# A change to a kernel

A Trainium2 kernel in raw Bass. Each change is traced through the code before it is run; then its result is given, and at the end why.

## The inputs

From the reference program:

~~~python
D_MODEL = 1024
BATCH = 1
SEQ = 1024
DEPTH = 2
DEC_BATCH = 8
DEC_SEQ = 4
PAST_LEN = 1024
PAGE_SIZE = 128
N_MIXERS = 2
N_SWA_LAYERS = (DEPTH + 1) // 2
N_MLA_LAYERS = DEPTH // 2
SWA_HEADS = 16
SWA_KV_HEADS = 4
SWA_GROUP = SWA_HEADS // SWA_KV_HEADS
SWA_HEAD_DIM = 64
WINDOW = 128
SWA_BLOCK = WINDOW
MLA_HEADS = 16
MLA_Q_LORA = 384
MLA_KV_LORA = 256
MLA_NOPE = 64
MLA_ROPE = 32
MLA_V = 64
MLA_Q_BLOCK = 128
ROPE_THETA = 10000.0
N_GROUPS = 8
EXPERTS_PER_GROUP = 8
N_EXPERTS = N_GROUPS * EXPERTS_PER_GROUP
TOP_K = 2
D_EXPERT = 256
MOE_BLOCK = 128
RMS_EPS = 1e-6
NEG_INF = -1e30
kernel_name = 'hybrid_swa_mla_hmoe_step'
~~~

The reference program's inputs, by name, type and shape:

~~~text
x_prompt: float32 [1, 1024, 1024]
x_sample: float32 [8, 4, 1024]
cache_swa_k: float32 [1, 8, 128, 4, 64]
cache_swa_v: float32 [1, 8, 128, 4, 64]
cache_mla_latent: float32 [1, 80, 128, 256]
cache_mla_krope: float32 [1, 80, 128, 32]
page_table: int32 [8, 8]
norm_attn: float32 [2, 1024]
norm_ffn: float32 [2, 1024]
norm_final: float32 [1024]
swa_w_qkv: float32 [1, 1024, 1536]
swa_b_qkv: float32 [1, 1536]
swa_sinks: float32 [1, 16]
swa_w_o: float32 [1, 1024, 1024]
swa_b_o: float32 [1, 1024]
mla_w_dqkv: float32 [1, 1024, 672]
mla_norm_q: float32 [1, 384]
mla_norm_kv: float32 [1, 256]
mla_w_uq: float32 [1, 384, 1536]
mla_w_uk: float32 [1, 256, 16, 64]
mla_w_uv: float32 [1, 256, 16, 64]
mla_w_o: float32 [1, 1024, 1024]
moe_w_group: float32 [2, 1024, 8]
moe_b_group: float32 [2, 8]
moe_w_expert: float32 [2, 1024, 64]
moe_b_expert: float32 [2, 64]
moe_w_gate: float32 [2, 64, 1024, 256]
moe_w_up: float32 [2, 64, 1024, 256]
moe_w_down: float32 [2, 64, 256, 1024]
~~~

## The kernel

This version passes the check below. Parts that the changes do not touch are left out, as marked.

~~~python
from contextlib import ExitStack
import numpy as np
import concourse.bass as bass
from concourse import mybir
F32 = mybir.dt.float32
I32 = mybir.dt.int32
ACT = mybir.ActivationFunctionType
ALU = mybir.AluOpType
AX = mybir.AxisListType
P = 128
D = 1024
SEQ = 1024
NB = 8
NT = 4
NS = NB * NT
PT = SEQ // P
TILES = PT + 1
ROWS = TILES * P
KC = D // P
HEADS = 16
KVH = 4
GRP = HEADS // KVH
HD = 64
# ... lines 24 to 28 left out
NOPE = 64
ROPE = 32
QD = NOPE + ROPE
# ... lines 32 to 55 left out
    first = np.where(ok & (k >= WIN), -dist, NEG)
    sb = np.zeros((P, WIN + NT))
# ... lines 58 to 62 left out
    causal = np.where(np.arange(P)[None, :] <= q, 0.0, NEG)
# ... lines 64 to 87 left out
def over_tiles(eng, body):
    body(0, 0, False)
    body(1, 1, False)
    with eng.Fori(2, PT - 1, 2) as t:
        body(t, 0, False)
        body(t + 1, 1, False)
    body(PT, 0, True)
def nth(t, s):
    return (t - s + 2) * 8
def wait_if(eng, sem, n):
    if not isinstance(n, int) or n > 0:
        eng.wait_ge(sem, n)
# ... lines 100 to 102 left out
class Chain:
    def __init__(self, eng, sem, per_tile=0):
        self.eng, self.sem, self.per_tile, self.base, self.n = eng, sem, per_tile, 0, 0
    def tile(self, t):
        self.base, self.n = t * self.per_tile, 0
    def link(self, ins):
        self.n += 1
        ins.then_inc(self.sem, 1)
        self.eng.wait_ge(self.sem, self.base + self.n)
# ... lines 112 to 115 left out
class Phase:
# ... lines 117 to 123 left out
    def sb(self, name, shape, dt=F32):
        return self.stack.enter_context(self.nc.sbuf_tensor(self.tag + name, shape, dt))
    def ps(self, name, shape, dt=F32):
        return self.stack.enter_context(self.nc.psum_tensor(self.tag + name, shape, dt))
    def sem(self, name):
        self.taken.append(self.nc.alloc_semaphore(self.tag + name))
        return self.taken[-1]
    def sems(self, name, n):
        return [self.sem(f"{name}{i}") for i in range(n)]
# ... lines 133 to 158 left out
    ident = cst["ident"]
    PAIRS = HEADS // 2
# ... lines 161 to 165 left out
        bias = c.sb("bias", [P, QKV])
# ... lines 167 to 170 left out
        ps_t = c.ps("ps_t", [P, D])
        ps_q = c.ps("ps_q", [P, 2, 512])
        ps_s = c.ps("ps_s", [P, 2, 2, 2 * WIN])
        ps_p = c.ps("ps_p", [P, 4, P])
        ps_o = c.ps("ps_o", [P, HEADS // 2, HD])
# ... lines 176 to 185 left out
            qT = c.sb("qT", [P, KC, P])
            kT = c.sb("kT", [P, 2, KVH, P])
            s = c.sb("s", [P, 2, 2, 2 * WIN])
            p = c.sb("p", [P, 2, 2, 2 * WIN])
            pT = c.sb("pT", [P, 2, 4, P])
            nm, den, tmp, esink = (c.sb(n, [P, HEADS]) for n in ("nm", "den", "tmp", "esink"))
            w_in, small_in = c.sems("w_in", 3), c.sem("small_in")
            x_in = c.sems("x_in", 2)
# ... lines 194 to 197 left out
            s_made, s_done, p_done = c.sem("s_made"), c.sem("s_done"), c.sem("p_done")
            pT_made, pT_done, o_made, o_done = (c.sem(n) for n in ("pT_made", "pT_done", "o_made", "o_done"))
            es_in, es_done = c.sem("es_in"), c.sem("es_done")
            chain, kv_out = c.sem("chain"), c.sem("kv_out")
# ... lines 202 to 251 left out
                    def exps(i):
                        n = PAIRS * t + i
                        eng.wait_ge(s_done, n + 1)
                        wait_if(eng, pT_made, n - 1)
                        if i % 4 == 0:
                            wait_if(eng, o_done, 2 * t + i // 4 - 1)
                        for j in range(2):
                            hh = head(i, j)
                            ins = eng.activation(p[:, i % 2, j, :], s[:, i % 2, j, :], ACT.Exp,
                                                 bias=nm[:, hh:hh + 1], accum_out=den[:, hh:hh + 1])
                            ins.then_inc(p_done, 1)
# ... lines 263 to 386 left out
                    def scores(i):
                        wait_if(eng, s_done, PAIRS * t + i - 1)
                        g = i // 2
                        a = HD * (i % 2)
                        for j in range(2):
                            for b, which in enumerate((1 - sl, sl)):
                                ins = eng.matmul(ps_s[:, i % 2, j, WIN * b:WIN * b + WIN], qT[a:a + HD, 2 * g + j, :],
                                                 kT[a:a + HD, which, g, :], start=True, stop=True)
                        ins.then_inc(s_made, 1)
                    def turn(i):
                        n = PAIRS * t + i
                        eng.wait_ge(p_done, 2 * n + 2)
                        wait_if(eng, pT_done, n)
                        for j in range(2):
                            for b in range(2):
                                ins = eng.transpose(ps_p[:, 2 * j + b, :], p[:, i % 2, j, WIN * b:WIN * b + WIN], ident[:])
                        ins.then_inc(pT_made, 1)
# ... lines 404 to 432 left out
def swa_sample_attention(nc, io, dram, cst, o_all, stack, q, kv, sink, ps_t, ps_q, ps_s, ps_p, ps_o):
    ident = cst["ident"]
    NK = WIN + NT
    with ExitStack() as inner:
# ... lines 437 to 440 left out
        bias = c.sb("bias", [P, NK])
        sinkr = c.sb("sinkr", [P, 1])
        qs = c.sb("qs", [HD, NB, KVH, 32])
        kT = c.sb("kT", [HD, NB, KVH, NK])
        s = c.sb("s", [P, NB, NK])
        nm, den, es, rden = (c.sb(n, [P, NB]) for n in ("nm", "den", "es", "rden"))
        pT = c.sb("pT", [P, NB, P])
        pnT = c.sb("pnT", [NT, NB, P])
        o = c.sb("o", [P, NB, HD])
        cache_in, vn_in, sink_in, outs, o_out, o_in = (c.sem(n) for n in ("cache_in", "vn_in", "sink_in", "outs", "o_out", "o_in"))
        cleared, turned, copied, q_made, q_done, made, done = (c.sem(n) for n in ("cleared", "turned", "copied", "q_made", "q_done", "made", "done"))
        s_made, s_added, chain, exped = c.sem("s_made"), c.sem("s_added"), c.sem("chain"), c.sem("exped")
# ... lines 453 to 534 left out
        def _(eng):
# ... lines 536 to 569 left out
            for b in range(NB):
                for g in range(KVH):
                    r = slice(32 * g, 32 * g + 32)
# ... lines 573 to 579 stand in the diff
        c = Phase(nc, stack, f"c{layer}_")
# ... lines 581 to 583 left out
        b_out = c.sb("b_out", [P, D])
# ... lines 585 to 602 stand in the diff
        block = stack.enter_context(nc.Block())
# ... lines 604 to 626 stand in the diff
            eng.dma_start(wr[:, :, NG:], io["moe_w_expert"][layer].rearrange("(p c) n -> p c n", c=KC)).then_inc(small_in, 16)
            eng.dma_start(gain[:], io["norm_ffn"][layer:layer + 1, :].partition_broadcast(P)).then_inc(small_in, 16)
            eng.dma_start(b_r[:, 0:NG], io["moe_b_group"][layer:layer + 1, :].partition_broadcast(P)).then_inc(small_in, 16)
            eng.dma_start(b_r[:, NG:], io["moe_b_expert"][layer:layer + 1, :].partition_broadcast(P)).then_inc(small_in, 16)
            if layer == 0:
                eng.dma_start(b_out[:], b_o.partition_broadcast(P)).then_inc(small_in, 16)
            def oT_out(t):
                eng.wait_ge(oT_made, t + 1)
                eng.copy(oT[:], ps_t[:].rearrange("p (c j) -> p c j", c=KC)).then_inc(oT_done, 1)
# ... lines 636 to 646 stand in the diff
                wait_if(eng, sq_done, t)
                eng.activation(junk[:], x1[:, sl, :], ACT.Square, accum_out=ss[:, sl, :]).then_inc(sq_done, 1)
                eng.wait_ge(ms_done, t + 1)
# ... lines 650 to 656 stand in the diff
                eng.wait_ge(h_out[sl], nth(PT - sl, sl) if sl == 0 else nth(PT - 1, 1))
        @block.gpsimd
        def _(eng):
            if layer == 0:
                eng.wait_ge(small_in, 96)
# ... lines 662 to 668 stand in the diff
            eng.wait_ge(small_in, 96 if layer == 0 else 80)
            def logits(t):
                eng.wait_ge(r_made, t + 1)
                eng.tensor_tensor(lg[:, t, :], ps_r[:, 0:NG + NE], b_r[:], ALU.add).then_inc(r_done, 1)
            def body(t, sl, last):
                ch.tile(t)
                if layer == 0:
# ... lines 676 to 682 stand in the diff
                eng.tensor_tensor(x1[:, sl, :], ps_y[:].rearrange("p a b -> p (a b)"), x[:, sl, :], ALU.add).then_inc(x1_done, 1)
                eng.wait_ge(sq_done, t + 1)
# ... lines 685 to 706 stand in the diff
                wait_if(eng, hT_done, t)
                for k in range(KC):
                    ins = eng.transpose(ps_h[:, P * k:P * k + P], h[:, sl, P * k:P * k + P], ident[:])
                ins.then_inc(hT_made, 1)
            def route(t):
                eng.wait_ge(hT_done, t + 1)
                wait_if(eng, r_done, t)
# ... lines 714 to 739 stand in the diff
    ident = cst["ident"]
    with ExitStack() as stack:
        c = Phase(nc, stack, f"m{layer}_")
# ... lines 743 to 757 left out
        ps_y = c.ps("ps_y", [P, 2, 512])
# ... lines 759 to 779 left out
        with ExitStack() as inner:
# ... lines 781 to 805 left out
                r.sem(n) for n in ("chain", "exp_in", "exp_done", "oh_in", "cum_made", "tbl_in", "tbl_made"))
# ... lines 807 to 820 left out
            def _(eng):
                eng.wait_ge(oh_in, 1)
                for n, (a, b) in enumerate(((0, 5), (5, T + 1))):
                    width = (b - a) * NE
# ... lines 825 to 941 left out
        with ExitStack() as inner:
# ... lines 943 to 1069 left out
            def _(eng):
                def turn(k):
                    eng.wait_ge(xg_in[k % 3], 16 * (k // 3) + 16)
                    if k:
                        eng.wait_ge(xT_done, k)
                    for i in range(KC):
                        ins = eng.transpose(ps_x[:, P * i:P * i + P], xg[:, k % 3, P * i:P * i + P], ident[:])
                    ins.then_inc(xT_made, 1)
# ... lines 1078 to 1121 left out
                for first, end in ((0, EARLY), (EARLY, EPAIRS)):
# ... lines 1123 to 1127 left out
                    for k in range(first, end):
# ... lines 1129 to 1137 left out
                        if k + 1 < end:
                            turn(k + 1)
                        if k > first:
# ... lines 1141 to 1147 stand in the diff
        w = c.sb("w", [P, KC, DQ])
        wq = c.sb("wq", [P, 3, HEADS * QD])
# ... lines 1150 to 1163 left out
        t4 = c.sb("t4", [P, 4, HEADS, ROPE // 2])
        q = c.sb("q", [P, HEADS, QD])
        qT = c.sb("qT", [QD, HEADS, P])
        ps_t = c.ps("ps_t", [P, D])
# ... lines 1168 to 1174 stand in the diff
         cT_made, cT_done, q_made, q_done, qr_done, qT_made, qT_done, chain) = (c.sem(n) for n in (
             "x2_done", "sq_done", "ms_done", "rms_done", "h_done", "hT_made", "hT_done", "a_made", "a_done", "sq2_done", "ms2_done",
             "rms2_done", "c_done", "cT_made", "cT_done", "q_made", "q_done", "qr_done", "qT_made", "qT_done", "chain"))
# ... lines 1178 to 1180 left out
        def _(eng):
            ys = dram["expert_rows"].rearrange("(t p k) d -> t p k d", p=P, k=2)
            def load(t, sl):
                eng.dma_start(x[:, sl, :], rows("x_ffn")[t]).then_inc(x_in[sl], 16)
                eng.dma_start(yr[:, sl], ys[t]).then_inc(x_in[sl], 16)
            load(0, 0)
            for k in range(KC):
                eng.dma_start(w[:, k, :], io["mla_w_dqkv"][0].rearrange("(p c) n -> p c n", c=KC)[:, k, :]).then_inc(w_in, 16)
# ... lines 1189 to 1194 stand in the diff
                eng.wait_ge(h_done, t - 1)
# ... lines 1196 to 1201 stand in the diff
            rot = io["o_mla_krope_prompt"][0, 0].rearrange("(t p) d -> t p d", p=P)
            def body(t, sl, last):
                eng.wait_ge(c_done, t + 1)
                if last:
                    eng.dma_start(io["o_mla_latent_sample"][0].rearrange("b t d -> (b t) d"), ckv[0:NS, sl, :]).then_inc(c_out[sl], 16)
                    eng.dma_start(io["o_mla_krope_sample"][0].rearrange("b t d -> (b t) d"), kr[0:NS, sl, :]).then_inc(c_out[sl], 16)
                else:
                    eng.dma_start(lat[t], ckv[:, sl, :]).then_inc(c_out[sl], 16)
                    eng.dma_start(rot[t], kr[:, sl, :]).then_inc(c_out[sl], 16)
# ... lines 1211 to 1274 left out
        def _(eng):
            NORM, LATE, ROT = 2, 4 + 6, 6
# ... lines 1277 to 1305 left out
            PER = LATE + NORM + ROT
# ... lines 1307 to 1331 left out
        def _(eng):
# ... lines 1333 to 1380 left out
                        eng.wait_ge(hT_done, t + 2)
                    q_turn(t - 1)
# ... lines 1383 to 1499 stand in the diff
                for n in range(2):
                    for k in range(2):
# ... lines 1502 to 1563 stand in the diff
    with ExitStack() as stack:
# ... lines 1565 to 1578 left out
        causal = c.sb("causal", [R, NT])
        p = c.sb("p", [R, SEQ + NT])
        sn = c.sb("sn", [R, NT])
        nm, den, rden = (c.sb(n, [R, 3]) for n in ("nm", "den", "rden"))
        pT = c.sb("pT", [P, PAGES, R])
        pnT = c.sb("pnT", [NT, R])
        ol = c.sb("ol", [R, KVL])
        olT = c.sb("olT", [P, 2, HEADS, NB, NT])
        ps_a = c.ps("ps_a", [P, D])
        ps_s = c.ps("ps_s", [P, SEQ])
        ps_n = c.ps("ps_n", [P, 512])
        ps_p = c.ps("ps_p", [P, 512])
        ps_o = c.ps("ps_o", [P, 512])
        ps_u = c.ps("ps_u", [P, 512])
        table_in, small_in, page_in = c.sem("table_in"), c.sem("small_in"), c.sems("page_in", 3)
# ... lines 1594 to 1611 left out
        def _(eng):
# ... lines 1613 to 1625 left out
            for b in range(NB):
# ... lines 1627 to 1632 left out
                eng.activation(p[:, 0:SEQ], ps_s[0:R, :], ACT.Exp, bias=nm[:, 2:3], scale=SC, accum_out=den[:, 0:1]).then_inc(p_done, 1)
                eng.activation(p[:, SEQ:], sn[:], ACT.Exp, bias=nm[:, 2:3], scale=SC, accum_out=den[:, 1:2]).then_inc(p_done, 1)
# ... lines 1635 to 1641 stand in the diff
                eng.wait_ge(wT_made, r + 1)
                eng.tensor_copy(w_ukT[:, 4 * r:4 * r + 4].rearrange("p h c j -> p (h c j)"), ps_a[0:NOPE, :]).then_inc(wT_done, 1)
# ... lines 1644 to 1649 left out
            for b in range(NB):
# ... lines 1651 to 1667 left out
                eng.wait_ge(o_made, b + 1)
                eng.tensor_scalar(ol[:], ps_o[0:R, 0:KVL], rden[:, 1:2], None, ALU.mult).then_inc(o_done, 1)
                eng.wait_ge(oT_made, b + 1)
# ... lines 1671 to 1677 stand in the diff
            for r in range(4):
# ... lines 1679 to 1703 left out
            for b in range(NB):
# ... lines 1705 to 1735 left out
                ins.then_inc(o_made, 1)
                eng.wait_ge(o_done, b + 1)
                for k in range(2):
# ... lines 1739 to 1748 stand in the diff
        c = Phase(nc, stack, "f_")
# ... lines 1750 to 1755 left out
        small_in, chain = c.sem("small_in"), c.sem("chain")
        x_in, stored = c.sems("x_in", 2), c.sems("stored", 2)
        x3_done, sq_done, ms_done, rms_done, y_done = (c.sem(n) for n in ("x3_done", "sq_done", "ms_done", "rms_done", "y_done"))
# ... lines 1759 to 1764 left out
            def body(t, sl, last):
                wait_if(eng, y_done, t - 1)
                eng.dma_start(x[:, sl, :], rows[t]).then_inc(x_in[sl], 16)
                eng.dma_start(yr[:, sl], ys[t]).then_inc(x_in[sl], 16)
# ... lines 1769 to 1772 left out
            def body(t, sl, last):
                eng.wait_ge(x3_done, t + 1)
                wait_if(eng, sq_done, t)
                eng.activation(junk[:], x[:, sl, :], ACT.Square, accum_out=ss[:, sl, :]).then_inc(sq_done, 1)
                eng.wait_ge(ms_done, t + 1)
                eng.activation(rms[:, sl, :], ms[:, sl, :], ACT.Sqrt).then_inc(rms_done, 1)
                eng.wait_ge(y_done, t + 1)
                if last:
                    eng.dma_start(io["o_y_sample"].rearrange("b t d -> (b t) d"), out[0:NS, sl, :]).then_inc(stored[sl], 16)
                else:
                    eng.dma_start(prompt[t], out[:, sl, :]).then_inc(stored[sl], 16)
# ... lines 1784 to 1813 left out
def build(nc, io):
    dram = {
        "x0": nc.dram_tensor("x0", (P, D), F32).ap(),
        "x_attn": nc.dram_tensor("x_attn", (ROWS, D), F32).ap(),
        "x_ffn": nc.dram_tensor("x_ffn", (ROWS, D), F32).ap(),
        "normed": nc.dram_tensor("normed", (ROWS, D), F32).ap(),
        "expert_rows": nc.dram_tensor("expert_rows", (2 * ROWS, D), F32).ap(),
        "q_heads": nc.dram_tensor("q_heads", (HEADS, QD, ROWS), F32).ap(),
        "o_sample": nc.dram_tensor("o_sample", (NB, NT, HEADS, HD), F32).ap(),
    }
    with ExitStack() as stack:
        c = Phase(nc, stack, "")
        cst = {
            "ident": c.sb("ident", [P, P]), "before": c.sb("before", [P, P]), "iota": c.sb("iota", [P, P]),
            "ones": c.sb("ones", [P, P]), "causal": c.sb("causal", [P, P]),
            "rope": c.sb("rope", [P, TILES, 2, ROPE // 2]), "valid": c.sb("valid", [P, TILES]),
            "aid": c.sb("aid", [P, TILES]), "rank": c.sb("rank", [P, EPG]),
        }
        lg = c.sb("lg", [P, TILES, NG + NE])
        gates = c.sb("gates", [P, 2, TILES])
        setup_phase(nc, io, dram, cst)
# ... lines 1835 to 1852 stand in the diff
    "x_prompt", "x_sample", "cache_swa_k", "cache_swa_v", "cache_mla_latent", "cache_mla_krope", "page_table",
    "norm_attn", "norm_ffn", "norm_final", "swa_w_qkv", "swa_b_qkv", "swa_sinks", "swa_w_o", "swa_b_o",
    "mla_w_dqkv", "mla_norm_q", "mla_norm_kv", "mla_w_uq", "mla_w_uk", "mla_w_uv", "mla_w_o",
# ... lines 1856 to 1863 left out
    io = {}
    for name, a in arrays.items():
        io[name] = nc.dram_tensor(name, a.shape, mybir.dt.from_np(a.dtype), kind="ExternalInput").ap()
    for name, shape in OUTPUTS:
        io[name] = nc.dram_tensor(name, shape, F32, kind="ExternalOutput").ap()
# ... lines 1869 to 1871 left out
~~~

## The check

Each version is built for the chip and then run in the instruction-level simulator with its race detector on. The run must end, and the outputs must be finite and agree with the reference within bounds. A version can fail by a data race, a semaphore race, a deadlock, NaN or inf, wrong values, a read of memory that it has not written, or a refusal by the build. The simulator fills memory that was never written with NaN and refuses most reads of bytes that still belong to an earlier tile.

## Change 1, to the kernel above

~~~diff
--- before.py
+++ after.py
@@ -573,7 +573,7 @@
                     eng.matmul(ps_o[r, b, :], pT[:, b, r], vc[:, b, HD * g:HD * g + HD], start=True, stop=False)
                     ins = eng.matmul(ps_o[r, b, :], pnT[:, b, r], vn[:, b, HD * g:HD * g + HD], start=False, stop=True)
             ins.then_inc(s_made, 1)
-def output_projection_phase(nc, io, dram, cst, layer, o_all, lg):
+def output_projection_phase(nc, io, dram, cst, layer, o_all, lg, turned):
     ident = cst["ident"]
     w_o, b_o = (io["swa_w_o"], io["swa_b_o"]) if layer == 0 else (io["mla_w_o"], None)
     with ExitStack() as stack:
@@ -585,18 +585,17 @@
         b_r = c.sb("b_r", [P, NG + NE])
         x = c.sb("x", [P, 2, D])
         x1 = c.sb("x1", [P, 2, D])
-        o = c.sb("o", [P, 2, D])
         junk = c.sb("junk", [P, D])
         ss, ms, rms, rstd = (c.sb(n, [P, 2, 1]) for n in ("ss", "ms", "rms", "rstd"))
         h = c.sb("h", [P, 2, D])
-        oT = c.sb("oT", [P, KC, P])
+        oT = None if turned else c.sb("oT", [P, KC, P])
         hT = c.sb("hT", [P, KC, P])
-        ps_t = c.ps("ps_t", [P, D])
+        ps_t = None if turned else c.ps("ps_t", [P, D])
         ps_y = c.ps("ps_y", [P, 2, 512])
         ps_h = c.ps("ps_h", [P, D])
         ps_r = c.ps("ps_r", [P, 512])
         w_in, small_in = c.sems("w_in", 2), c.sem("small_in")
-        x_in, o_in, x1_out, h_out = c.sems("x_in", 2), c.sems("o_in", 2), c.sems("x1_out", 2), c.sems("h_out", 2)
+        x_in, x1_out, h_out = c.sems("x_in", 2), c.sems("x1_out", 2), c.sems("h_out", 2)
         (oT_made, oT_done, y_made, biased, x1_done, sq_done, ms_done, rms_done, h_done, hT_made, hT_done, r_made, r_done,
          chain) = (c.sem(n) for n in ("oT_made", "oT_done", "y_made", "biased", "x1_done", "sq_done", "ms_done", "rms_done",
                                       "h_done", "hT_made", "hT_done", "r_made", "r_done", "chain"))
@@ -604,23 +603,24 @@
         rows = lambda name: dram[name].rearrange("(t p) d -> t p d", p=P)
         prompt = io["x_prompt"][0].rearrange("(t p) d -> t p d", p=P)
         NSMALL = 4 + (layer == 0)
+        def each_tile(body):
+            for t in range(TILES):
+                body(t, t % 2, t == PT)
         @block.sync
         def _(eng):
             def body(t, sl, last):
-                if isinstance(t, int) and t == 1:
+                if t == 1:
                     for n in range(2):
                         for k in range(0, KC, 2):
                             cols = slice(512 * n, 512 * n + 512)
                             eng.dma_start(w[:, k:k + 2, cols], w_o[0].rearrange("(c p) n -> p c n", p=P)[:, k:k + 2, cols]).then_inc(w_in[n], 16)
-                wait_if(eng, oT_made, t - 1)
-                eng.dma_start(o[:, sl, :], o_all[:, t, :]).then_inc(o_in[sl], 16)
                 wait_if(eng, x1_done, t - 1)
                 if layer:
                     src = rows("x_attn")[t]
                 else:
                     src = dram["x0"] if last else prompt[t]
                 eng.dma_start(x[:, sl, :], src).then_inc(x_in[sl], 16)
-            over_tiles(eng, body)
+            each_tile(body)
         @block.scalar
         def _(eng):
             eng.dma_start(wr[:, :, 0:NG], io["moe_w_group"][layer].rearrange("(p c) n -> p c n", c=KC)).then_inc(small_in, 16)
@@ -636,11 +636,12 @@
             def hT_out(t):
                 eng.wait_ge(hT_made, t + 1)
                 eng.copy(hT[:], ps_h[:].rearrange("p (c j) -> p c j", c=KC)).then_inc(hT_done, 1)
-            oT_out(0)
+            if not turned:
+                oT_out(0)
             def body(t, sl, last):
-                if not isinstance(t, int) or t > 0:
+                if t:
                     hT_out(t - 1)
-                if not last:
+                if not last and not turned:
                     oT_out(t + 1)
                 eng.wait_ge(x1_done, t + 1)
                 eng.dma_start(rows("x_ffn")[t], x1[:, sl, :]).then_inc(x1_out[sl], 16)
@@ -650,7 +651,7 @@
                 eng.activation(rms[:, sl, :], ms[:, sl, :], ACT.Sqrt).then_inc(rms_done, 1)
                 eng.wait_ge(h_done, t + 1)
                 eng.dma_start(rows("normed")[t], h[:, sl, :]).then_inc(h_out[sl], 16)
-            over_tiles(eng, body)
+            each_tile(body)
             hT_out(PT)
             for sl in range(2):
                 eng.wait_ge(x1_out[sl], nth(PT - sl, sl) if sl == 0 else nth(PT - 1, 1))
@@ -662,7 +663,7 @@
                 def body(t, sl, last):
                     eng.wait_ge(x_in[sl], nth(t, sl))
                     eng.tensor_tensor(x[:, sl, :], x[:, sl, :], b_out[:], ALU.add).then_inc(biased, 1)
-                over_tiles(eng, body)
+                each_tile(body)
         @block.vector
         def _(eng):
             ch = Chain(eng, chain, 1)
@@ -676,7 +677,7 @@
                     eng.wait_ge(biased, t + 1)
                 else:
                     eng.wait_ge(x_in[sl], nth(t, sl))
-                if not (isinstance(t, int) and t < 2):
+                if t >= 2:
                     eng.wait_ge(x1_out[sl], nth(t, sl) - 16)
                     wait_if(eng, sq_done, t - 1)
                 eng.wait_ge(y_made, t + 1)
@@ -685,22 +686,21 @@
                 eng.tensor_scalar(ms[:, sl, :], ss[:, sl, :], 1.0 / D, EPS, ALU.mult, ALU.add).then_inc(ms_done, 1)
                 eng.wait_ge(rms_done, t + 1)
                 ch.link(eng.reciprocal(rstd[:, sl, :], rms[:, sl, :]))
-                if not (isinstance(t, int) and t < 2):
+                if t >= 2:
                     eng.wait_ge(h_out[sl], nth(t, sl) - 16)
                     eng.wait_ge(hT_made, t - 1)
                 eng.scalar_tensor_tensor(out=permuted(h[:, sl, :]), in0=natural(x1[:, sl, :]), scalar=rstd[:, sl, :],
                                          in1=natural(gain[:]), op0=ALU.mult, op1=ALU.mult).then_inc(h_done, 1)
-                if not isinstance(t, int) or t > 0:
+                if t:
                     logits(t - 1)
-            over_tiles(eng, body)
+            each_tile(body)
             logits(PT)
         @block.tensor
         def _(eng):
-            def o_turn(t, sl):
-                eng.wait_ge(o_in[sl], nth(t, sl))
+            def o_turn(t):
                 wait_if(eng, oT_done, t)
                 for k in range(KC):
-                    ins = eng.transpose(ps_t[:, P * k:P * k + P], o[:, sl, P * k:P * k + P], ident[:])
+                    ins = eng.transpose(ps_t[:, P * k:P * k + P], o_all[:, t, P * k:P * k + P], ident[:])
                 ins.then_inc(oT_made, 1)
             def h_turn(t, sl):
                 eng.wait_ge(h_done, t + 1)
@@ -714,26 +714,29 @@
                 for k in range(KC):
                     ins = eng.matmul(ps_r[:, 0:NG + NE], hT[:, k, :], wr[:, k, :], start=k == 0, stop=k == KC - 1)
                 ins.then_inc(r_made, 1)
-            o_turn(0, 0)
+            if not turned:
+                o_turn(0)
             def body(t, sl, last):
-                first = isinstance(t, int) and t == 0
-                eng.wait_ge(oT_done, t + 1)
+                first = t == 0
+                if not turned:
+                    eng.wait_ge(oT_done, t + 1)
                 wait_if(eng, x1_done, t)
                 for n in range(2):
                     if first:
                         eng.wait_ge(w_in[n], 16 * (KC // 2))
                     for k in range(KC):
-                        ins = eng.matmul(ps_y[:, n, :], oT[:, k, :], w[:, k, 512 * n:512 * n + 512], start=k == 0, stop=k == KC - 1)
+                        o_now = o_all[:, k, P * t:P * t + P] if turned else oT[:, k, :]
+                        ins = eng.matmul(ps_y[:, n, :], o_now, w[:, k, 512 * n:512 * n + 512], start=k == 0, stop=k == KC - 1)
                     if n == 0 and not first:
                         h_turn(t - 1, 1 - sl)
                 ins.then_inc(y_made, 1)
-                if not last:
-                    o_turn(t + 1, 1 - sl)
+                if not last and not turned:
+                    o_turn(t + 1)
                 if first:
                     eng.wait_ge(small_in, 96 if layer == 0 else 80)
                 else:
                     route(t - 1)
-            over_tiles(eng, body)
+            each_tile(body)
             h_turn(PT, 0)
             route(PT)
 def moe_phase(nc, io, dram, cst, layer, lg, gates):
@@ -1141,7 +1144,7 @@
                             down_pair(k - 1)
                     h_turn(end - 1)
                     down_pair(end - 1)
-def mla_projection_phase(nc, io, dram, cst, gates, cT, krT, c_sample):
+def mla_projection_phase(nc, io, dram, cst, gates, cT, krT, c_sample, w_uv):
     ident = cst["ident"]
     with ExitStack() as stack:
         c = Phase(nc, stack, "p_")
@@ -1168,7 +1171,7 @@
         ps_q = c.ps("ps_q", [P, 3, 512])
         ps_c = c.ps("ps_c", [P, 512])
         ps_k = c.ps("ps_k", [P, 512])
-        w_in, wq_in, small_in = c.sem("w_in"), c.sem("wq_in"), c.sem("small_in")
+        w_in, wq_in, wv_in, small_in = c.sem("w_in"), c.sem("wq_in"), c.sem("wv_in"), c.sem("small_in")
         x_in, c_out = c.sems("x_in", 2), c.sems("c_out", 2)
         x2_out, qT_out = c.sems("x2_out", 2), c.sem("qT_out")
         (x2_done, sq_done, ms_done, rms_done, h_done, hT_made, hT_done, a_made, a_done, sq2_done, ms2_done, rms2_done, c_done,
@@ -1189,6 +1192,7 @@
             load(1, 1)
             for k in range(3):
                 eng.dma_start(wq[:, k, :], io["mla_w_uq"][0].rearrange("(c p) n -> p c n", p=P)[:, k, :]).then_inc(wq_in, 16)
+            eng.dma_start(w_uv[:], io["mla_w_uv"][0].rearrange("(c p) h d -> p c (h d)", p=P)).then_inc(wv_in, 16)
             def body(t, sl, last):
                 if isinstance(t, int) and t < 2:
                     return
@@ -1196,6 +1200,7 @@
                 eng.wait_ge(x2_out[sl], nth(t, sl) - 16)
                 load(t, sl)
             over_tiles(eng, body)
+            eng.wait_ge(wv_in, 16)
         @block.gpsimd
         def _(eng):
             lat = io["o_mla_latent_prompt"][0, 0].rearrange("(t p) d -> t p d", p=P)
@@ -1383,117 +1388,156 @@
             over_tiles(eng, body)
             queries(PT)
             q_turn(PT)
-def mla_prompt_phase(nc, io, dram, cst, cT, krT, o_all, w_uv):
-    ORDER = list(range(PT - 1, -1, -1))
+def mla_prompt_phase(nc, io, dram, cst, cT, krT, oT_all, w_uv):
+    GROUPS = ((7, 0, 6, 1), (5, 2, 4, 3))
+    PLACE = {6: 0, 7: 1, 0: 2, 1: 3, 2: 0, 3: 1, 4: 2, 5: 3}
+    UNITS = [(g, n, s) for g in range(2) for n in GROUPS[g] for s in range(2)]
+    NU = len(UNITS)
+    PAIRS = HEADS // 2
+    RD_AT, KEYS_AT = (9, 1), 11
     ident = cst["ident"]
     SC = float(QD) ** -0.5
+    def blocks(n):
+        if n >= 6:
+            return slice(n - 6, n - 6 + 2 * n + 1, 2)
+        if n <= 1:
+            return slice(16 + n, 16 + 3 * n + 1, 2)
+        return slice(n - 2, n - 2 + 4 * n + 1, 4)
+    def products(g):
+        if g:
+            return [[(4 * t + max(0, t - 2), 4 * t + 4, max(0, t - 2), t == 0, t == PT - 3)] for t in range(6)]
+        steps = [[(2 * t, 2 * t + 2, 0, t == 0, False)] for t in range(7)]
+        steps[0].append((16, 18, 2, False, False))
+        steps[1].append((19, 20, 3, False, False))
+        steps.append([(15, 16, 1, False, True)])
+        return [steps[0], steps[1], steps[2] + steps[3], steps[4], steps[5], steps[6] + steps[7]]
     with ExitStack() as stack:
         c = Phase(nc, stack, "h_")
         v = c.sb("v", [P, PT, HEADS * HD])
-        qT = c.sb("qT", [QD, 2, SEQ])
-        kT = c.sb("kT", [QD, 2, SEQ])
-        wk = c.sb("wk", [P, 2, 2, NOPE])
+        qT = c.sb("qT", [QD, 2, 2, SEQ])
+        kT = c.sb("kT", [QD, 2, 2, SEQ])
+        wk = c.sb("wk", [P, 2, HEADS * NOPE])
         p = c.sb("p", [P, 2, SEQ])
-        pT = c.sb("pT", [P, 2, PT, P])
-        nm = c.sb("nm", [P, 2, PT])
-        den = c.sb("den", [P, PT])
-        rden = c.sb("rden", [P, PT])
+        pT = [c.sb("pT0", [P, 2, 20, P]), c.sb("pT1", [P, 2, 24, P])]
+        nm = c.sb("nm", [P, 2, NU])
+        den = c.sb("den", [P, 2, 4, 2])
+        rden = c.sb("rden", [P, 2, 4, 2])
+        rdw = c.sb("rdw", [P, 2, 4, 2, HD])
+        rdB = c.sb("rdB", [P, 2, 512])
         ps_s = c.ps("ps_s", [P, 2, SEQ])
         ps_p = c.ps("ps_p", [P, SEQ])
-        ps_o = c.ps("ps_o", [P, PT, HD])
-        wv_in, rot_in = c.sem("wv_in"), c.sem("rot_in")
+        ps_o = c.ps("ps_o", [P, 2, 512])
+        wk_in, rot_in = c.sem("wk_in"), c.sem("rot_in")
         q_in = c.sems("q_in", 2)
-        (v_made, v_done, kn_made, kn_done, s_made, masked, nm_done, p_done, pT_made, pT_done, o_made, o_done, den_used, chain) = (
-            c.sem(n) for n in ("v_made", "v_done", "kn_made", "kn_done", "s_made", "masked", "nm_done", "p_done", "pT_made",
-                               "pT_done", "o_made", "o_done", "den_used", "chain"))
+        (v_made, v_done, kn_made, kn_done, s_made, nm_done, p_done, pT_made, pT_done, rden_done, rd_made, rd_done, chain) = (
+            c.sem(n) for n in ("v_made", "v_done", "kn_made", "kn_done", "s_made", "nm_done", "p_done", "pT_made",
+                               "pT_done", "rden_done", "rd_made", "rd_done", "chain"))
+        o_made, o_done = c.sems("o_made", 2), c.sems("o_done", 2)
         block = stack.enter_context(nc.Block())
-        def over_heads(eng, body):
-            body(0, 0, False)
-            body(1, 1, False)
-            with eng.Fori(2, HEADS - 3, 2) as hh:
-                body(hh, 0, False)
-                body(hh + 1, 1, False)
-            body(HEADS - 2, 0, False)
-            body(HEADS - 1, 1, True)
         @block.sync
         def _(eng):
-            eng.dma_start(w_uv[:], io["mla_w_uv"][0].rearrange("(c p) h d -> p c (h d)", p=P)).then_inc(wv_in, 16)
-            for sl in range(2):
-                eng.dma_start(kT[NOPE:QD, sl, :], krT[NOPE:QD, 0:SEQ]).then_inc(rot_in, 16)
-            def body(hh, sl, last):
-                if not (isinstance(hh, int) and hh < 2):
-                    eng.wait_ge(o_made, hh - 1)
-                eng.dma_start(qT[:, sl, :], dram["q_heads"][hh][:, 0:SEQ]).then_inc(q_in[sl], 16)
-                eng.dma_start(wk[:, sl], io["mla_w_uk"][0].rearrange("(c p) h d -> h p c d", p=P)[hh]).then_inc(q_in[sl], 16)
-            over_heads(eng, body)
+            eng.dma_start(wk[:], io["mla_w_uk"][0].rearrange("(c p) h d -> p c (h d)", p=P)).then_inc(wk_in, 16)
+            for b in range(2):
+                for s in range(2):
+                    eng.dma_start(kT[NOPE:QD, b, s, :], krT[NOPE:QD, 0:SEQ]).then_inc(rot_in, 16)
+            for cc in range(PAIRS):
+                if cc >= 2:
+                    eng.wait_ge(s_made, NU * (cc - 1))
+                eng.dma_start(qT[:, cc % 2], dram["q_heads"][2 * cc:2 * cc + 2, :, 0:SEQ].rearrange("h d s -> d h s")).then_inc(q_in[cc % 2], 16)
         @block.scalar
         def _(eng):
             for t in range(PT):
                 eng.wait_ge(v_made, t + 1)
                 eng.copy(v[:, t, :], ps_s[:, t % 2, :]).then_inc(v_done, 1)
-            def keys_out(hh, sl):
-                eng.wait_ge(kn_made, hh + 1)
-                eng.copy(kT[0:NOPE, sl, :], ps_p[0:NOPE, :]).then_inc(kn_done, 1)
-            keys_out(0, 0)
-            def body(hh, sl, last):
-                for i in range(PT):
-                    n = ORDER[i]
-                    m = PT * hh + i
-                    width = P * (n + 1)
-                    eng.wait_ge(nm_done, m + 1)
-                    wait_if(eng, pT_made, m - 1)
-                    if i == 0:
-                        wait_if(eng, den_used, hh)
-                    eng.activation(p[:, i % 2, 0:width], ps_s[:, i % 2, 0:width], ACT.Exp, bias=nm[:, 1, n:n + 1], scale=SC,
-                                   accum_out=den[:, n:n + 1]).then_inc(p_done, 1)
-                    if i == PT // 2 and not last:
-                        keys_out(hh + 1, 1 - sl)
-                    if n < 4:
-                        continue
-                    eng.wait_ge(pT_made, m + 1)
-                    eng.copy(pT[:, i % 2, 0:n + 1, :], ps_p[:, 0:width].rearrange("p (t j) -> p t j", j=P)).then_inc(pT_done, 1)
-            over_heads(eng, body)
+            def keys_out(cc):
+                eng.wait_ge(kn_made, cc + 1)
+                eng.copy(kT[0:NOPE, cc % 2, 0, :], ps_p[0:NOPE, :]).then_inc(kn_done, 1)
+            def exps(m):
+                g, n, s = UNITS[m % NU]
+                width = P * (n + 1)
+                eng.wait_ge(nm_done, m + 1)
+                if m >= 2:
+                    eng.wait_ge(pT_made, m - 1)
+                if m % 8 == 0 and m >= NU:
+                    eng.wait_ge(rden_done, m // 8 - 1)
+                eng.activation(p[:, m % 2, 0:width], ps_s[:, m % 2, 0:width], ACT.Exp, bias=nm[:, 1, m % NU:m % NU + 1], scale=SC,
+                               accum_out=den[:, g, PLACE[n], s:s + 1]).then_inc(p_done, 1)
+            def probs_out(m):
+                g, n, s = UNITS[m % NU]
+                if n < 4:
+                    return
+                eng.wait_ge(pT_made, m + 1)
+                wait_if(eng, o_made[g], m // NU)
+                eng.copy(pT[g][:, s, blocks(n), :], ps_p[:, 0:P * n + P].rearrange("p (t j) -> p t j", j=P)).then_inc(pT_done, 1)
+            def recips_out(r):
+                eng.wait_ge(rd_made, r + 1)
+                if r >= 2:
+                    eng.wait_ge(o_done[r % 2], r // 2)
+                eng.copy(rdB[:, r % 2, :], ps_p[:, 0:512]).then_inc(rd_done, 1)
+            keys_out(0)
+            for m in range(NU * PAIRS):
+                cc, u = m // NU, m % NU
+                exps(m)
+                if m:
+                    probs_out(m - 1)
+                if u == RD_AT[0] + 1:
+                    recips_out(2 * cc)
+                if u == RD_AT[1] + 1 and cc:
+                    recips_out(2 * cc - 1)
+                if u == KEYS_AT + 2 and cc + 1 < PAIRS:
+                    keys_out(cc + 1)
+            recips_out(2 * PAIRS - 1)
         @block.vector
         def _(eng):
-            PER = PT + 1
-            ch = Chain(eng, chain, PER)
-            def rows_out(hh):
-                eng.wait_ge(o_made, hh + 1)
-                eng.tensor_tensor(o_all[:, 0:PT, bass.ds(hh * HD, HD)], ps_o[:], rden[:].unsqueeze(2).to_broadcast([P, PT, HD]),
-                                  ALU.mult).then_inc(o_done, 1)
-            def body(hh, sl, last):
-                ch.tile(hh)
-                def probs_out(i):
-                    n = ORDER[i]
-                    if n >= 4:
-                        return
-                    width = P * (n + 1)
-                    eng.wait_ge(pT_made, PT * hh + i + 1)
-                    eng.tensor_copy(pT[:, i % 2, 0:n + 1, :], ps_p[:, 0:width].rearrange("p (t j) -> p t j", j=P)).then_inc(pT_done, 1)
-                for i in range(PT):
-                    n = ORDER[i]
-                    m = PT * hh + i
-                    width = P * (n + 1)
-                    eng.wait_ge(s_made, m + 1)
-                    eng.tensor_tensor(ps_s[:, i % 2, P * n:width], ps_s[:, i % 2, P * n:width], cst["causal"][:], ALU.add).then_inc(masked, 1)
-                    eng.wait_ge(masked, m + 1)
-                    if i == 0:
-                        wait_if(eng, p_done, m)
-                    ch.link(eng.tensor_reduce(nm[:, 0, n:n + 1], ps_s[:, i % 2, 0:width], AX.X, ALU.max, negate=True))
-                    eng.tensor_scalar(nm[:, 1, n:n + 1], nm[:, 0, n:n + 1], SC, None, ALU.mult).then_inc(nm_done, 1)
-                    if i:
-                        probs_out(i - 1)
-                    if i == 1 and not (isinstance(hh, int) and hh == 0):
-                        rows_out(hh - 1)
-                probs_out(PT - 1)
-                eng.wait_ge(p_done, PT * hh + PT)
-                ch.link(eng.reciprocal(rden[:], den[:]))
-                eng.sem_inc(den_used, 1)
-            over_heads(eng, body)
-            rows_out(HEADS - 1)
+            ch = Chain(eng, chain)
+            def keys_out(cc):
+                eng.wait_ge(kn_made, cc + 1)
+                eng.tensor_copy(kT[0:NOPE, cc % 2, 1, :], ps_p[NOPE:P, :]).then_inc(kn_done, 1)
+            def probs_out(m):
+                g, n, s = UNITS[m % NU]
+                if n >= 4:
+                    return
+                eng.wait_ge(pT_made, m + 1)
+                wait_if(eng, o_made[g], m // NU)
+                eng.tensor_copy(pT[g][:, s, blocks(n), :], ps_p[:, 0:P * n + P].rearrange("p (t j) -> p t j", j=P)).then_inc(pT_done, 1)
+            def recips(r):
+                eng.wait_ge(p_done, 8 * r + 8)
+                wait_if(eng, rd_made, r - 1)
+                ch.link(eng.reciprocal(rden[:, r % 2], den[:, r % 2]))
+                eng.tensor_copy(rdw[:, r % 2], rden[:, r % 2].unsqueeze(3).to_broadcast([P, 4, 2, HD])).then_inc(rden_done, 1)
+            def rows_out(r):
+                cc, g = r // 2, r % 2
+                eng.wait_ge(rd_done, r + 1)
+                eng.wait_ge(o_made[g], cc + 1)
+                if g:
+                    eng.tensor_tensor(oT_all[:, cc, 2 * P:6 * P], ps_o[:, 1, :], rdB[:, 1, :], ALU.mult).then_inc(o_done[1], 1)
+                else:
+                    ch.link(eng.tensor_tensor(oT_all[:, cc, 6 * P:SEQ], ps_o[:, 0, 0:2 * P], rdB[:, 0, 0:2 * P], ALU.mult))
+                    eng.tensor_tensor(oT_all[:, cc, 0:2 * P], ps_o[:, 0, 2 * P:], rdB[:, 0, 2 * P:], ALU.mult).then_inc(o_done[0], 1)
+            keys_out(0)
+            for m in range(NU * PAIRS):
+                cc, u = m // NU, m % NU
+                g, n, s = UNITS[u]
+                width = P * (n + 1)
+                eng.wait_ge(s_made, m + 1)
+                ch.link(eng.tensor_tensor(ps_s[:, m % 2, P * n:width], ps_s[:, m % 2, P * n:width], cst["causal"][:], ALU.add))
+                ch.link(eng.tensor_reduce(nm[:, 0, u:u + 1], ps_s[:, m % 2, 0:width], AX.X, ALU.max, negate=True))
+                eng.tensor_scalar(nm[:, 1, u:u + 1], nm[:, 0, u:u + 1], SC, None, ALU.mult).then_inc(nm_done, 1)
+                if m:
+                    probs_out(m - 1)
+                if m and u % 8 == 0:
+                    recips(m // 8 - 1)
+                if u == KEYS_AT + 2 and cc + 1 < PAIRS:
+                    keys_out(cc + 1)
+                if u == NU - 1:
+                    rows_out(2 * cc)
+                if u == 7 and cc:
+                    rows_out(2 * cc - 1)
+            probs_out(NU * PAIRS - 1)
+            recips(2 * PAIRS - 1)
+            rows_out(2 * PAIRS - 1)
         @block.tensor
         def _(eng):
-            eng.wait_ge(wv_in, 16)
             for t in range(PT):
                 if t >= 2:
                     eng.wait_ge(v_done, t - 1)
@@ -1502,62 +1546,91 @@
                         ins = eng.matmul(ps_s[:, t % 2, 512 * n:512 * n + 512], cT[:, k, P * t:P * t + P], w_uv[:, k, 512 * n:512 * n + 512],
                                          start=k == 0, stop=k == 1)
                 ins.then_inc(v_made, 1)
-            def keys(hh, sl):
-                eng.wait_ge(q_in[sl], 2 * nth(hh, sl))
+            def keys(cc):
                 for n in range(2):
                     for k in range(2):
-                        ins = eng.matmul(ps_p[0:NOPE, 512 * n:512 * n + 512], wk[:, sl, k, :], cT[:, k, 512 * n:512 * n + 512],
+                        ins = eng.matmul(ps_p[:, 512 * n:512 * n + 512], wk[:, k, P * cc:P * cc + P], cT[:, k, 512 * n:512 * n + 512],
                                          start=k == 0, stop=k == 1)
                 ins.then_inc(kn_made, 1)
-            keys(0, 0)
-            eng.wait_ge(rot_in, 32)
-            eng.wait_ge(v_done, PT)
-            def scores(hh, sl, i):
-                n = ORDER[i]
-                m = PT * hh + i
-                wait_if(eng, p_done, m - 1)
+            def scores(m):
+                cc, u = m // NU, m % NU
+                g, n, s = UNITS[u]
+                if u == 0:
+                    eng.wait_ge(q_in[cc % 2], 16 * (cc // 2) + 16)
+                    eng.wait_ge(kn_done, 2 * cc + 2)
+                if m >= 2:
+                    eng.wait_ge(p_done, m - 1)
                 for a in range(0, P * (n + 1), 512):
                     b = min(a + 512, P * (n + 1))
-                    ins = eng.matmul(ps_s[:, i % 2, a:b], qT[:, sl, P * n:P * n + P], kT[:, sl, a:b], start=True, stop=True)
+                    ins = eng.matmul(ps_s[:, m % 2, a:b], qT[:, cc % 2, s, P * n:P * n + P], kT[:, cc % 2, s, a:b], start=True, stop=True)
                 ins.then_inc(s_made, 1)
-            eng.wait_ge(kn_done, 1)
-            scores(0, 0, 0)
-            scores(0, 0, 1)
-            def body(hh, sl, last):
-                def turn(i):
-                    n = ORDER[i]
-                    m = PT * hh + i
-                    eng.wait_ge(p_done, m + 1)
-                    wait_if(eng, pT_done, m)
-                    for t in range(n + 1):
-                        ins = eng.transpose(ps_p[:, P * t:P * t + P], p[:, i % 2, P * t:P * t + P], ident[:])
-                    ins.then_inc(pT_made, 1)
-                def values(i):
-                    n = ORDER[i]
-                    eng.wait_ge(pT_done, PT * hh + i + 1)
-                    if i == 0:
-                        wait_if(eng, o_done, hh)
-                    for t in range(n + 1):
-                        ins = eng.matmul(ps_o[:, n, :], pT[:, i % 2, t, :], v[:, t, bass.ds(hh * HD, HD)], start=t == 0, stop=t == n)
-                    if i == PT - 1:
-                        ins.then_inc(o_made, 1)
-                for i in range(PT):
-                    early = i == PT // 2 and not last
-                    if early:
-                        eng.wait_ge(pT_done, PT * hh + i)
-                        keys(hh + 1, 1 - sl)
-                        values(i - 1)
-                        eng.wait_ge(kn_done, hh + 2)
-                    turn(i)
-                    if i + 2 < PT:
-                        scores(hh, sl, i + 2)
-                    elif not last:
-                        scores(hh + 1, 1 - sl, i + 2 - PT)
-                    if i and not early:
-                        values(i - 1)
-                values(PT - 1)
-            over_heads(eng, body)
-def mla_sample_phase(nc, io, dram, cst, cT, krT, c_sample, o_all, w_uv):
+            def turn(m):
+                g, n, s = UNITS[m % NU]
+                eng.wait_ge(p_done, m + 1)
+                for t in range(n + 1):
+                    ins = eng.transpose(ps_p[:, P * t:P * t + P], p[:, m % 2, P * t:P * t + P], ident[:])
+                ins.then_inc(pT_made, 1)
+            def recips_turn(r):
+                eng.wait_ge(rden_done, r + 1)
+                for i in range(4):
+                    ins = eng.transpose(ps_p[:, P * i:P * i + P], rdw[:, r % 2, i].rearrange("p s d -> p (s d)"), ident[:])
+                ins.then_inc(rd_made, 1)
+            def values(r, i):
+                cc, g = r // 2, r % 2
+                if i == 0:
+                    eng.wait_ge(pT_done, 8 * r + 8)
+                    wait_if(eng, o_done[g], cc)
+                steps = products(g)
+                t = {0: (0, 1, 2, 4, 5, 6), 1: (0, 1, 2, 3, 4, 5)}[g][i]
+                for n, (a, b, at, start, stop) in enumerate(steps[i]):
+                    key = t
+                    if g == 0:
+                        key = a // 2 if a < 16 else (a - 16) // 2
+                    for s in range(2):
+                        h0 = HD * (2 * cc + s)
+                        ins = eng.matmul(ps_o[HD * s:HD * s + HD, g, P * at:P * (at + b - a)], v[:, key, h0:h0 + HD],
+                                         pT[g][:, s, a:b, :], start=start, stop=stop)
+                if i == 5:
+                    ins.then_inc(o_made[g], 1)
+            eng.wait_ge(wk_in, 16)
+            keys(0)
+            eng.wait_ge(rot_in, 64)
+            eng.wait_ge(v_done, PT)
+            scores(0)
+            scores(1)
+            for m in range(NU * PAIRS):
+                cc, u = m // NU, m % NU
+                r = m // 8 - 1
+                after_keys = u == KEYS_AT + 1 and cc + 1 < PAIRS
+                after_rd = u == RD_AT[0] + 1 or (u == RD_AT[1] + 1 and cc)
+                special = after_keys or after_rd
+                if special:
+                    if r >= 0 and u % 8 < 6:
+                        values(r, u % 8)
+                    if m + 2 < NU * PAIRS:
+                        scores(m + 2)
+                    if after_keys:
+                        eng.wait_ge(kn_done, 2 * cc + 4)
+                    if after_rd:
+                        eng.wait_ge(rd_done, 2 * cc + 1 if u == RD_AT[0] + 1 else 2 * cc)
+                eng.wait_ge(pT_done, m)
+                turn(m)
+                if not special:
+                    if m + 2 < NU * PAIRS:
+                        scores(m + 2)
+                    if r >= 0 and u % 8 < 6:
+                        values(r, u % 8)
+                if u == RD_AT[0] or (u == RD_AT[1] and cc):
+                    eng.wait_ge(pT_done, m + 1)
+                    recips_turn(r)
+                if u == KEYS_AT and cc + 1 < PAIRS:
+                    eng.wait_ge(pT_done, m + 1)
+                    keys(cc + 1)
+            eng.wait_ge(pT_done, NU * PAIRS)
+            recips_turn(2 * PAIRS - 1)
+            for i in range(6):
+                values(2 * PAIRS - 1, i)
+def mla_sample_phase(nc, io, dram, cst, cT, krT, c_sample, oT_all, w_uv):
     ident = cst["ident"]
     SC = float(QD) ** -0.5
     R = HEADS * NT
@@ -1635,7 +1708,7 @@
         @block.vector
         def _(eng):
             ch = Chain(eng, chain)
-            ch.link(eng.memset(o_all[:, PT, :], 0.0))
+            ch.link(eng.memset(oT_all[:, :, SEQ + NS:], 0.0))
             eng.wait_ge(small_in, 16 * (5 + NB))
             ch.link(eng.tensor_copy(qrb[:].rearrange("p b h t -> p h b t"), qr[:].rearrange("p h (b t) -> p h b t", b=NB)))
             for r in range(4):
@@ -1671,7 +1744,7 @@
                 for k in range(2):
                     eng.tensor_copy(olT[:, k, :, b, :], ps_u[:, R * k:R * k + R].rearrange("p (h t) -> p h t", h=HEADS)).then_inc(oT_done, 1)
             eng.wait_ge(y_made, 1)
-            eng.tensor_copy(o_all[0:NS, PT, :], ps_a[0:NS, :]).then_inc(y_done, 1)
+            eng.tensor_copy(oT_all[:, :, SEQ:SEQ + NS], ps_a[:, 0:HEADS // 2 * NS].rearrange("p (c r) -> p c r", r=NS)).then_inc(y_done, 1)
         @block.tensor
         def _(eng):
             eng.wait_ge(small_in, 16 * (5 + NB))
@@ -1739,10 +1812,12 @@
                     ins = eng.transpose(ps_u[:, R * k:R * k + R], ol[:, P * k:P * k + P], ident[0:R, 0:R])
                 ins.then_inc(oT_made, 1)
             eng.wait_ge(oT_done, 2 * NB)
-            for hh in range(HEADS):
+            for cc in range(HEADS // 2):
                 for k in range(2):
-                    ins = eng.matmul(ps_a[0:NS, HD * hh:HD * hh + HD], olT[:, k, hh].rearrange("p b t -> p (b t)"),
-                                     w_uv[:, k, HD * hh:HD * hh + HD], start=k == 0, stop=k == 1)
+                    for s in range(2):
+                        hh = 2 * cc + s
+                        ins = eng.matmul(ps_a[HD * s:HD * s + HD, NS * cc:NS * cc + NS], w_uv[:, k, HD * hh:HD * hh + HD],
+                                         olT[:, k, hh].rearrange("p b t -> p (b t)"), start=k == 0, stop=k == 1)
             ins.then_inc(y_made, 1)
 def final_phase(nc, io, dram, cst, gates):
     with ExitStack() as stack:
@@ -1835,18 +1910,18 @@
         with ExitStack() as attn:
             o_all = attn.enter_context(nc.sbuf_tensor("o_all0", [P, TILES, D], F32))
             swa_attention_phase(nc, io, dram, cst, o_all)
-            output_projection_phase(nc, io, dram, cst, 0, o_all, lg)
+            output_projection_phase(nc, io, dram, cst, 0, o_all, lg, False)
         moe_phase(nc, io, dram, cst, 0, lg, gates)
         with ExitStack() as attn:
-            o_all = attn.enter_context(nc.sbuf_tensor("o_all1", [P, TILES, D], F32))
+            oT_all = attn.enter_context(nc.sbuf_tensor("oT_all1", [P, KC, ROWS], F32))
             with ExitStack() as lat:
                 a = lambda n, sh: lat.enter_context(nc.sbuf_tensor(n, sh, F32))
                 cT, krT, c_sample = a("cT", [P, 2, ROWS]), a("krT", [QD, ROWS]), a("c_sample", [NS, KVL])
                 w_uv = a("w_uv", [P, 2, HEADS * HD])
-                mla_projection_phase(nc, io, dram, cst, gates, cT, krT, c_sample)
-                mla_prompt_phase(nc, io, dram, cst, cT, krT, o_all, w_uv)
-                mla_sample_phase(nc, io, dram, cst, cT, krT, c_sample, o_all, w_uv)
-            output_projection_phase(nc, io, dram, cst, 1, o_all, lg)
+                mla_projection_phase(nc, io, dram, cst, gates, cT, krT, c_sample, w_uv)
+                mla_prompt_phase(nc, io, dram, cst, cT, krT, oT_all, w_uv)
+                mla_sample_phase(nc, io, dram, cst, cT, krT, c_sample, oT_all, w_uv)
+            output_projection_phase(nc, io, dram, cst, 1, oT_all, lg, True)
         moe_phase(nc, io, dram, cst, 1, lg, gates)
         final_phase(nc, io, dram, cst, gates)
 INPUTS = [
~~~

### Trace

1. The diff, in order.
- Output projection: new parameter `turned`. `o` and `o_in` go. `oT` and `ps_t` become None when turned, the loops are fully unrolled, and the matmul reads `o_all[:, k, P * t:P * t + P]`.
- MLA projection: a `w_uv` load on `wv_in`, waited for by the sync queue at its end.
- MLA prompt: head pairs and 16 units per pair; new layouts for `qT`, `kT`, `wk`, `pT`, `den`; new `rdw`, `rdB`; `ps_o` [P,2,512]; sems `wk_in`, `rden_done`, `rd_made`, `rd_done`, `o_made` and `o_done` in pairs. All engine programs are rewritten.
- MLA sample: writes `oT_all` columns SEQ onward, with `ps_a` transposed.
- Build: `oT_all` [P, KC, ROWS] and the new arguments.

2. Output projection, turned. Does chunk k of `oT_all` match `w_o`? The weights load as `"(c p) n -> p c n"`, so chunk c on partition p is row 128c+p. The prompt phase puts head 2cc+s, element d, on partition 64s+d of chunk cc, which is row 128cc+64s+d. They match. With turned set, `oT_out`, `o_turn` and the `oT_done` wait all disappear together, leaving no orphan wait. For layer 0, `o_all` was finished in the previous phase, and `o_turn(t)` keeps `wait_if(eng, oT_done, t)` before rewriting `ps_t`. At t=8, `nth(8,0)` is 80 = 5 loads of 16 in slot 0, as it should be.

3. `w_uv`: one DMA, 16 on `wv_in`, and the sync queue waits for 16 before its program ends. The first reader is in the next phase, so the removed wait there is covered.

4. Space. Prompt tiles in bytes per partition: v 32768, qT 16384, kT 16384, wk 8192, p 8192, pT0 20480, pT1 24576, rdw 4096, rdB 4096, small ones 256, giving 135424. With the outer 36864+9216+4608+1024+8192 and roughly 6500 of constants, about 201800 is used against about 212,800. It fits. PSUM: 4+2+2 banks = 8.

5. Block layout. Group 0: n=6 takes 0,2..12; n=7 takes 1,3..15; n=0 takes 16; n=1 takes 17,19. The products read 0..13, 15, 16..17 and 19, never the unwritten 14 or 18. Keys are a//2, or (a-16)//2: 19 gives 1, 15 gives 7. Group 1: n=2 is 0,4,8; n=5 is 3..23 by 4; t=3 reads 13..15 at place 1. All are written.
The start flag appears only on the first product of each bank for each half. The Trainium skill's PSUM page says it clears the bits of the whole bank over the written quadrants, so `(16, 18, 2, False, False)` overwrites fresh columns. The halves s=0 and s=1 are in different quadrants. This is sound.

6. Units. `UNITS` is u=0..7 for n = 7,7,0,0,6,6,1,1 and u=8..15 for n = 5,5,2,2,4,4,3,3. NU is 16.

7. Can `ps_p` be shared by turns, reciprocals and keys without overlap? The PE waits `pT_done` m+1 before `recips_turn` or `keys`, and the following unit waits for `rd_done` or `kn_done` before its own `turn`. Memory is protected, but each such wait needs the consumer to evacuate before it asks for the next turn. The consumer order therefore has to be run.

8. Reciprocals, cc=0. The PE at u=9 does turn(9), waits `pT_done` 10, then `recips_turn(0)`. At u=10 it waits `rd_done` 1 before turn(10). ScalarE at m=10 does exps(10), probs_out(9), then `recips_out(0)`, since `u == RD_AT[0] + 1`. exps(10) needs `pT_made` 9 and `nm_done` 11; scores(10) was issued at m=8. probs_out(9) has n=5 and needs `pT_made` 10, which turn(9) gave. So `rd_done` reaches 1. On VectorE, recips(0) runs at m=8 after `p_done` 8, so `rden_done` is 1 in time. This exchange proceeds.

9. Keys, cc=0. The PE at m=11 has `u == KEYS_AT`: turn(11), scores(13), then `wait_ge(pT_done, 12)`. Unit 11 has n=2, so VectorE copies it, in its loop trip m=12, which needs `s_made` 13; scores(12) came in trip 10. That completes. `keys(1)` then takes `kn_made` to 2.

10. The PE at m=12: `after_keys = u == KEYS_AT + 1 and cc + 1 < PAIRS` is true. It issues values(0,4) and scores(14), then `eng.wait_ge(kn_done, 2 * cc + 4)`, which is 4. scores(14) needs `p_done` 13, satisfied by exps(12), whose own waits are `nm_done` 13 and `pT_made` 11. Only after `kn_done` reaches 4 does turn(12) issue and raise `pT_made` to 13. `kn_done` stands at 2 from the two `keys_out(0)` calls, so both engines must run `keys_out(1)` before turn(12).

11. When does each do that? Both use `if u == KEYS_AT + 2 and cc + 1 < PAIRS:`, which is u=13.
VectorE at m=13: `s_made` 14 is given by scores(13) from trip 11, and the reduction goes through. probs_out(12) has n=4 and returns at once. Then `keys_out(1)` finds `kn_made` 2 and raises `kn_done` to 3.
ScalarE at m=13: exps(13) needs `nm_done` 14 and `pT_made` 12, both available. Next comes probs_out(12): n=4, so `if n < 4: return` does not fire, and it executes `eng.wait_ge(pT_made, m + 1)` with value 13. `keys_out(1)` stands behind that wait in ScalarE's program.

12. Could anything else supply the missing count? `kn_done` is raised only in the two `keys_out` functions and `pT_made` only in `turn`. ScalarE waits for `pT_made` 13, which needs turn(12); the PE waits for `kn_done` 4 before turn(12), which needs ScalarE's `keys_out(1)`. Each engine program runs its waits in order, so the cycle closes at 3 of 4. No timing affects it.

13. Remaining places. `qT` reload waits `NU * (cc - 1)` scores, exactly the end of pair cc-2. ScalarE reads `ps_p[0:NOPE]` while VectorE reads `ps_p[NOPE:P]`: different quadrants of the bank, which the PSUM page allows. The sample phase clears columns from SEQ+NS and fills SEQ to SEQ+NS, so all 1152 columns are defined. The 3-D moving operand `pT[g][:, s, a:b, :]` against a flat output has matching element counts; how the builder compares shapes is not printed.

14. Weighing. The shape question is only possible, whereas the cycle of steps 10 to 12 holds on every schedule in the first head pair, before any prompt output is complete. The forecast is a run that stops with the PE waiting on `kn_done` and ScalarE on `pT_made`.

Verdict before the run: it deadlocks (chance of passing: 3 in 100).

### Result

The version deadlocked.

~~~text
DeadlockException: Deadlock detected!
simulate(): machine quiescent with 11 timeline(s) still parked — deadlock:
  Core 0: PE waits for ACT, ACT waits for PE.
  The program has branches, so an instruction said to be still to come may never run.
  Core 0: PE is stuck at I-9667 (EventSemaphore, just before kernel.py:1571): h_kn_done (Sem107) is 3 and must be >= 4. ACT I-7778 (TensorCopy, kernel.py:1454) would add 1, but comes 1 instruction after I-7776, where ACT is stuck; 12 more instructions would add to it.
  Core 0: ACT is stuck at I-7776 (TensorCopy, kernel.py:1471): h_pT_made (Sem111) is 12 and must be >= 13. PE I-9672 (Matmult, kernel.py:1571) would add 1, but comes 5 instructions after I-9667, where PE is stuck; 115 more instructions would add to it.
  Core 0: PL is stuck at I-11138 (EventSemaphore, just before kernel.py:122): barrier_Pool_Activation_PE_DVE_SP_gather (Sem96) is 0 and must be >= 4. ACT I-11129 (Drain, just after kernel.py:1476) would add 1, but comes 379 instructions af
~~~

## Trying a fix

Steps 10 to 12 of the trace found this: PE is held at `h_kn_done` 3 of 4, ACT at `h_pT_made` 12 of 13. ScalarE's `keys_out(1)` must precede `probs_out(12)`, so it belongs in trip `KEYS_AT + 1`. VectorE skips unit 12 and may keep its place.

~~~diff
--- before.py
+++ after.py
@@ -1485,5 +1485,5 @@
                 if u == RD_AT[1] + 1 and cc:
                     recips_out(2 * cc - 1)
-                if u == KEYS_AT + 2 and cc + 1 < PAIRS:
+                if u == KEYS_AT + 1 and cc + 1 < PAIRS:
                     keys_out(cc + 1)
             recips_out(2 * PAIRS - 1)
~~~

In trip 12, ScalarE runs `exps(12)`, which frees `scores(14)`; `probs_out(11)` returns because n is 2, and `keys_out(1)` needs only the `keys(1)` of PE's trip 11. VectorE adds the fourth count in trip 13 from `scores(13)`, already issued. Later pairs repeat this, and no count or space changes. The remaining risk is a fault after unit 12, such as the partial `stop` columns of `ps_o`, which the deadlock hid; the counts of `rd_done`, `o_made` and `o_done` retrace cleanly. Chance of passing: 87 in 100.

The patched version passed the check.

The run confirms the cure: with one number changed, ScalarE copies its half of `ps_p` before the wait for `turn(12)`, and no wait is dropped. The patched version was not run on a chip. `exps(13)` now stands behind ScalarE's key copy. VectorE's `KEYS_AT + 2` is right only while unit 12 has n of at least 4; `KEYS_AT + 1` there would remove that dependence, though no run tested it.

## Why change 1 failed

The deciding rule, from the code and the message, is that each engine meets its waits in program order, so a copy that frees the PE must stand before any wait for the PE's next turn.

Before the change, ScalarE called `keys_out(hh + 1, 1 - sl)` straight after the activation of trip `PT // 2`. There n is 3, so `if n < 4:` skips ScalarE's wait for that trip's transposes, which VectorE copies; ScalarE's first `pT_made` wait that needs that turn, `wait_if(eng, pT_made, m - 1)` at `i` = 6, comes after the key copy. A chip was not run, but the failing version's waits would hang it too.

The trace in hindsight. The forecast was right, and steps 10 to 12 decided it.

The cycle rests on printed lines. The space total in step 4 uses a rounded figure for the constants, whose tiles are printed in `build` and come to 6480 bytes; the failing version was built and simulated, which settles that it fits. Step 13's doubt about the 3-D moving operand `pT[g][:, s, a:b, :]` is settled too: the build accepted it. The patched version keeps that line, and its values agreed with the reference within the bounds. The block layout of step 5 and the output layout of step 2 are likewise borne out by that run.

To carry over. When several kinds of result share one PSUM buffer and the PE waits for one to be copied out before its next turn, check in each consumer's program that this copy comes before any wait for that next turn. Check it at the real unit sizes that select which engine copies.
